# A change to a kernel

A Trainium2 kernel in Tile. Each change is traced through the code before it is run; then its result is given, and at the end why.

## The inputs

From the reference program:

~~~python
D_MODEL = 1024
BATCH = 1
SEQ = 512
DEPTH = 2
DEC_BATCH = 1
DEC_SEQ = 256
PAST_LEN = 128
N_EVEN = (DEPTH + 1) // 2
N_ODD = DEPTH // 2
HY_WIDTH = D_MODEL // 2
HY_SHORT = 3
HY_EMB = 33
HY_BANDS = (HY_EMB - 1) // 2
HY_FILT = 64
HY_INNER = 2
HY_MAX_DECAY = math.log(1e-2) / 0.3
HY_MIN_DECAY = math.log(1e-2) / 1.5
MLA_HEADS = 8
MLA_NOPE = 64
MLA_ROPE = 32
MLA_V = 64
MLA_Q_RANK = 384
MLA_KV_RANK = 256
ROPE_THETA = 10000.0
Q_BLOCK = 128
EVEN_IN = 3 * HY_WIDTH + MLA_Q_RANK + MLA_KV_RANK + MLA_ROPE
EVEN_MIX = HY_WIDTH + MLA_HEADS * MLA_V
CF_WIDTH = D_MODEL // 2
CF_KERNEL = 31
POOL_WIDTH = D_MODEL // 2
POOL_WINDOWS = (2, 4, 8, 16)
POOL_GROUP = POOL_WIDTH // len(POOL_WINDOWS)
ODD_IN = 2 * CF_WIDTH + POOL_WIDTH
ODD_MIX = CF_WIDTH + POOL_WIDTH
D_FF = 4 * D_MODEL
DN_ALPHA = (2 * DEPTH) ** 0.25
DN_BETA = (8 * DEPTH) ** -0.25
LN_EPS = 1e-5
RMS_EPS = 1e-6
kernel_name = 'hyena_mla_conformer_pool_deepnorm_encoder'
_first_inputs = setup_inputs
~~~

The reference program's inputs, by name, type and shape:

~~~text
x_prompt: float32 [1, 512, 1024]
x_sample: float32 [1, 256, 1024]
ev_w_in: float32 [1, 1024, 2208]
hy_conv_w: float32 [1, 3, 1536]
hy_conv_b: float32 [1, 1536]
hy_filt_w1: float32 [1, 33, 64]
hy_filt_b1: float32 [1, 64]
hy_filt_w_inner: float32 [1, 2, 64, 64]
hy_filt_b_inner: float32 [1, 2, 64]
hy_filt_freq: float32 [1, 64]
hy_filt_w_out: float32 [1, 64, 1024]
hy_skip: float32 [1, 512]
mla_q_norm: float32 [1, 384]
mla_w_uq: float32 [1, 384, 768]
mla_kv_norm: float32 [1, 256]
mla_w_ukv: float32 [1, 256, 1024]
ev_w_out: float32 [1, 1024, 1024]
od_w_in: float32 [1, 1024, 1536]
od_b_in: float32 [1, 1536]
cf_dw_w: float32 [1, 31, 512]
cf_dw_b: float32 [1, 512]
cf_ln_g: float32 [1, 512]
cf_ln_b: float32 [1, 512]
pool_w: float32 [1, 4, 128, 128]
pool_scale: float32 [1, 512]
od_w_out: float32 [1, 1024, 1024]
od_b_out: float32 [1, 1024]
ln1_g: float32 [2, 1024]
ln1_b: float32 [2, 1024]
mlp_w1: float32 [2, 1024, 4096]
mlp_w2: float32 [2, 4096, 1024]
ln2_g: float32 [2, 1024]
ln2_b: float32 [2, 1024]
~~~

## The kernel

This version passes the check below. Parts that the changes do not touch are left out, as marked.

~~~python
import math
from contextlib import ExitStack
import numpy as np
import concourse.bass as bass
import concourse.tile as tile
from concourse import mybir
from concourse.masks import make_identity
F32 = mybir.dt.float32
F32R = mybir.dt.float32r
AF = mybir.ActivationFunctionType
ALU = mybir.AluOpType
AX = mybir.AxisListType
P = 128
D = 1024
KD = D // P
LP, LS = 512, 256
T = LP + LS
NT = T // P
SEQS = ((0, LP), (LP, LS))
# ... lines 20 to 28 left out
RC1 = 6.28125
RC2 = float(np.float32(TWO_PI - RC1))
RMAGIC = 12582912.0
# ... lines 32 to 56 stand in the diff
C_BI, C_DW, C_DB, C_CG, C_CBB, C_PS = 57, 69, 193, 197, 201, 205
NCOL = 209
def _feature_units(w):
# ... lines 60 to 67 left out
def _constants():
# ... lines 69 to 71 left out
    decay = np.zeros((8, P, 512), f)
# ... lines 73 to 75 left out
    for s, (off, L) in enumerate(SEQS):
# ... lines 77 to 81 left out
        dec = (np.exp((-t * dl).astype(f).astype(np.float64)) / L).astype(f)
        for e in range(2):
            for j in range(L // 256):
                decay[n] = dec[e::2][128 * j : 128 * j + 128]
                n += 1
        decay[6 + s] = dec[0::2][:128]
        decay[6 + s, 0] = 0.0
# ... lines 89 to 92 left out
        for e in range(2):
            tt = (2 * np.arange(h) + e)[:, None]
            th = np.pi * ((2 * k + 1) * tt % (4 * L)) / (2 * L)
# ... lines 96 to 104 left out
    for off, L in SEQS:
# ... lines 106 to 118 left out
        for off, L in SEQS:
# ... lines 120 to 182 left out
class _Encoder:
    def __init__(self, tc, d, outs):
        self.tc, self.nc, self.d, self.outs = tc, tc.nc, d, outs
        self.n = self.nw = 0
        self.nraw = {}
    def pool(self, name, bufs=1, side=None, space=None, reuse="tile"):
# ... lines 189 to 191 left out
        if space is not None:
# ... lines 193 to 196 left out
    def t(self, pool, shape, tag, dt=F32, bufs=None):
        self.n += 1
        kw = {} if bufs is None else {"bufs": bufs}
        return pool.tile(shape, dt, tag=tag, name=f"{tag}_{self.n}", **kw)
    def bank(self, use):
        tags = use if self.paired else {"a": "as", "b": "bo"}[use]
        return self.t(self.psum, [P, 512], tags[self.turn(use) % len(tags)], bufs=2)
    def bank2(self, tag):
        return self.t(self.psum, [P, 512], tag, bufs=2)
# ... lines 206 to 208 left out
    def hi(self, dst, src, eng="act"):
        if eng == "act":
            self.nc.scalar.activation(dst, src, AF.Copy)
        elif eng == "pool":
            self.nc.gpsimd.tensor_copy(dst, src)
        else:
            self.nc.vector.tensor_copy(dst, src)
    def lo(self, dst, src, hi, eng="dve"):
        e = self.nc.vector if eng == "dve" else self.nc.gpsimd
        e.tensor_tensor(out=dst, in0=src, in1=hi.bitcast(F32), op=ALU.subtract)
    def split(self, h, l, src, he="act", le="dve"):
        self.hi(h, src, he)
        self.lo(l, src, h, le)
    def ring(self):
        self.nw += 1
        return self.rings[self.nw % len(self.rings)]
    def raw(self, pool):
        return self.t(pool, [P, 1024], "raw", bufs=self.nraw[pool])
    def weights(self, src, n=1024, le="dve"):
        with self.tc.high_priority():
            pool = self.ring()
            raw = self.raw(pool)
            self.nc.sync.dma_start(raw[:, :n], src)
            h = self.t(pool, [P, 1024], "wh", F32R)
# ... lines 233 to 250 stand in the diff
        mm(out, a[0], b[1], start=False, stop=False)
        mm(out, a[1], b[0], start=False, stop=stop)
    def col(self, c):
# ... lines 254 to 259 left out
    def feature_tile(self, out, wu, x, off, n):
        wh, wl = (w.rearrange("p (k m) -> p k m", k=KD) for w in wu)
        for k in range(KD):
            xs = [q[:, k % 4, off : off + n] for q in x[k // 4]]
            self.mm3(out, (wh[:, k], wl[:, k]), xs, k == 0, k == KD - 1)
    def quads(self, pool, tag="quad"):
        return [
            tuple(self.t(pool, [P, 4, T], tag, F32R) for _ in range(2)) for _ in range(2)
        ]
    def run(self):
        tc = self.tc
        with self.pool("cp") as self.cp, self.pool("dr", space=bass.MemoryType.DRAM) as self.dr:
# ... lines 272 to 277 left out
            with self.pool("mx", 4, side="right") as mx:
                mix = self.even_mixer(mx)
                tok = tail.enter_context(self.pool("tok"))
                rb = tail.enter_context(self.pool("rb", 3))
                self.rings, self.nraw[rb], self.nw = [ra, ra, rb, rb, rb], 1, 4
                xs = ExitStack()
                xp = xs.enter_context(self.pool("xp", 4))
# ... lines 285 to 295 stand in the diff
                    xp2 = rs.enter_context(self.pool("xp2", 4, side="right"))
# ... lines 297 to 303 stand in the diff
        self.ident = self.t(cp, [P, P], "ident")
        make_identity(nc, self.ident)
        self.load_cols(cp, 0, C_BI)
        self.ones = self.t(cp, [P, P], "ones", F32R)
        nc.scalar.activation(self.ones, self.ident, AF.Copy, scale=0.0, bias=1.0)
    def ln_rows(self, pool, r):
        rows = [self.t(pool, [P, D], f"row{j}") for j in range(2)]
        for j, v in enumerate(rows):
            self.nc.sync.dma_start(v, self.d["rows"][r + j : r + j + 1, :].to_broadcast([P, D]))
        return rows
    def newton(self, out, var, tmp, eng):
        nc = self.nc
        eng.tensor_tensor(out=tmp, in0=out, in1=out, op=ALU.mult)
        nc.vector.tensor_tensor(out=tmp, in0=tmp, in1=var, op=ALU.mult)
        nc.vector.tensor_scalar(out=tmp, in0=tmp, scalar1=-0.5, scalar2=1.5, op0=ALU.mult, op1=ALU.add)
        nc.vector.tensor_tensor(out=out, in0=out, in1=tmp, op=ALU.mult)
    def rstd(self, mv, st):
# ... lines 321 to 326 left out
        nc.vector.tensor_scalar(out=v, in0=v, scalar1=LN_EPS, scalar2=None, op0=ALU.add)
# ... lines 328 to 334 left out
        nc.vector.tensor_scalar(out=t, in0=t, scalar1=-0.5, scalar2=1.5, op0=ALU.mult, op1=ALU.add)
        nc.vector.tensor_tensor(out=r, in0=r, in1=t, op=ALU.mult)
    def stats(self, t, pool):
# ... lines 338 to 340 left out
        for c in range(2):
            nc.vector.bn_stats(st[:, c], self.acc[t][:, c * 512 : c * 512 + 512])
        self.rstd(mv, [st])
        return mv
    def layer_norm(self, t, rows, pool, xq, bank):
        nc = self.nc
        acc, mv = self.acc[t], self.stats(t, pool)
        (g, b), mean, r, nb = rows, mv[:, 0:1], mv[:, 2:3], mv[:, 3:4]
        halves = [slice(h * 512, h * 512 + 512) for h in range(2)]
        fast = halves if FT[6 * self.site + t] == "d" else halves[1:]
        for sl in fast:
            nc.vector.scalar_tensor_tensor(
                out=acc[:, sl], in0=acc[:, sl], scalar=mean, in1=g[:, sl], op0=ALU.subtract, op1=ALU.mult
            )
        if len(fast) == 1:
            nc.vector.tensor_scalar(out=nb, in0=mean, scalar1=r, scalar2=-1.0, op0=ALU.mult, op1=ALU.mult)
            v = acc[:, halves[0]]
            nc.scalar.activation(v, v, AF.Identity, bias=nb, scale=r)
            nc.gpsimd.tensor_tensor(out=v, in0=v, in1=g[:, halves[0]], op=ALU.mult)
            nc.gpsimd.tensor_tensor(out=v, in0=v, in1=b[:, halves[0]], op=ALU.add)
        for sl in fast:
            nc.vector.scalar_tensor_tensor(
                out=acc[:, sl], in0=acc[:, sl], scalar=r, in1=b[:, sl], op0=ALU.mult, op1=ALU.add
            )
        if xq is None:
            for sl in halves:
                nc.sync.dma_start(self.outs[t][:, sl], acc[:, sl])
        if xq is None:
            return
        for h in (1, 0):
            ps = self.bank(bank)
            for j in range(4):
                k = 4 * h + j
                nc.tensor.transpose(ps[:, j * P : j * P + P], acc[:, k * P : k * P + P], self.ident)
            src = ps.rearrange("p (j t) -> p j t", j=4)
            self.split(xq[h][0][:, :, t * P : t * P + P], xq[h][1][:, :, t * P : t * P + P], src)
    def proj_part(self, ps, mix, t, ws, kps, first, last):
        for i, kp in enumerate(kps):
            for j in range(2):
                k = 2 * kp + j
                a = [q[:, k % 4, t * P : t * P + P] for q in mix[k // 4]]
                b = [w[:, j * 512 : j * 512 + 512] for w in ws[kp]]
                self.mm3(ps, a, b, first and i + j == 0, last and i == len(kps) - 1 and j == 1)
    def proj_add(self, ps, t, c):
# ... lines 385 to 392 stand in the diff
        nc = self.nc
        xq = self.quads(xp)
        for c in range(2):
            ws = self.proj_weights("w_eo", c, range(4))
            for t in range(NT):
                nc.sync.dma_start(self.acc[t][:, c * 512 : c * 512 + 512], self.d["xtok"][t][:, c * 512 : c * 512 + 512])
            if c == 1:
                rows = self.ln_rows(lp, 0)
            for t in range(NT):
                ps = self.bank("b")
                self.proj_part(ps, mix, t, ws, range(4), True, True)
                self.proj_add(ps, t, c)
# ... lines 405 to 408 left out
        return xq
    def out_proj_odd(self, odd, xp, lp):
        self.site = 2
# ... lines 412 to 426 stand in the diff
                self.layer_norm(t - LAG, rows, lp, xq, "b")
        norm(1)
        nx = [(4, 1), (5, 1), (4, 0), (5, 0)]
        for i, (t, c) in enumerate(nx):
            if i == 2:
                ws = self.proj_weights("w_oo", 0, (2, 3, 0, 1))
            full(t, c)
            u = 4 - LAG + i
            if u < 4:
                self.layer_norm(u, rows, lp, xq, "b")
# ... lines 437 to 443 stand in the diff
        H = T // 2
        add, sub = ALU.add, ALU.subtract
        with self.pool("ml") as mp:
            def raw_tile():
                return self.t(mp, [P, 1024], "mraw", bufs=RB)
            def up(ms):
                sq, wus = {}, {}
                for off, n in GRP:
                    for m in ms:
                        if m not in sq:
                            wus[m] = self.weights(w1[m])
                            sq[m] = self.t(mp, [P, T], "sq", bufs=SQB)
                        ps = self.bank2("a")
# ... lines 457 to 461 left out
            def halves(tag, src, n=T):
                v = [self.t(mp, [P, n], tag + q, F32R, bufs=2) for q in "hl"]
                self.split(*v, src)
                return [[q[:, i : i + H] for q in v] for i in range(0, n, H)]
            def tt(o, a, b, op, eng=nc.gpsimd):
                eng.tensor_tensor(out=o, in0=a, in1=b, op=op)
            def operands(a, b):
# ... lines 469 to 471 left out
                tt(s[:, :H], a[:, H:], b[:, H:], add, ve[0])
                tt(s[:, H:], s[:, :H], a[:, :H], sub, ve[1])
                tt(a[:, H:], a[:, :H], a[:, H:], sub, ve[2])
                o["A11"], o["S3"] = halves("oa", a)
                o["S1"], o["S2"] = halves("os", s)
                o["A12"], o["A22"] = halves("ob", b)
                tt(b[:, :H], b[:, :H], s[:, H:], sub, ve[3])
                (o["S4"],) = halves("o4", b[:, :H], H)
                return o
            def moving(e):
                def load(c, h):
                    with self.tc.high_priority():
# ... lines 484 to 494 left out
                with self.tc.high_priority():
                    tt(b11, b12, b11, sub)
                    t2 = raw_tile()
# ... lines 498 to 511 left out
            def products(e, ops):
                w = moving(e)
                u = [self.t(mp, [P, 512], f"u{j}") for j in range(3)]
                def product(name):
                    b, pss = next(w), [self.bank2(g) for g in "sbo"]
# ... lines 517 to 531 left out
                if e == 0:
                    for t in range(NT):
                        nc.gpsimd.tensor_scalar(
                            out=self.acc[t], in0=self.acc[t], scalar1=ALPHA, scalar2=None, op0=ALU.mult
                        )
                p1 = product("A11")
                for v, ps in zip(u, p1):
                    nc.scalar.activation(v, ps, AF.Copy)
                if "1" in MU:
                    into(0, 0, p1)
                else:
                    into(0, 0, u, "pool")
                p6 = product("S2")
                if "2" in MU:
                    into(0, 1, p1)
# ... lines 547 to 556 left out
                pss = product("S1")
                into(0, 1, pss)
                into(1, 1, pss)
# ... lines 560 to 566 left out
            for i in (0, 2):
                ops.append(operands(*up(tiles[0][i : i + 2])))
            for e in range(NE - 1):
                down = products(e, ops)
                ops, hid = [], {}
                for i, m in enumerate(tiles[e + 1]):
                    (sq,) = up((m,))
                    if e == NE - 2:
                        hid[m] = [q for q in zip(*halves("oa" if i < 2 else "ob", sq))]
# ... lines 576 to 583 stand in the diff
            else:
                xq = None
            rows = [raw_tile() for _ in range(2)]
            for j, v in enumerate(rows):
                nc.sync.dma_start(v, self.d["rows"][row + j : row + j + 1, :].to_broadcast([P, D]))
            e = NE - 1
            ws = [[self.weights(w2[c, 2 * e + j]) for j in range(2)] for c in range(2)]
            for t in range(NT):
                for c in range(2):
                    ps = self.bank("b")
                    for k in range(4):
                        a = [q[t // 3][:, t % 3 * P : t % 3 * P + P] for q in hid[4 * e + k]]
                        b = [w[:, (k % 2) * 512 : (k % 2) * 512 + 512] for w in ws[c][k // 2]]
                        self.mm3(ps, a, b, k == 0, k == 3)
                    accumulate(t, c, ps)
                self.layer_norm(t, rows, mp, xq, "a")
            return xq
# ... lines 601 to 612 stand in the diff
                    self.load_x(x, eb)
                self.mla_in(x, eb, sp, wu, self.filter_net(eb, sp))
            with self.pool("s2") as sp:
                for tag in S2.split():
                    if tag == "x0":
# ... lines 618 to 625 stand in the diff
        with self.pool("at") as ap:
            self.paired = True
            self.attention(ap, mix[1])
# ... lines 629 to 637 stand in the diff
            ld = self.nc.sync.dma_start(st, self.d["xT"][k, :, :LP])
            if k == AHEAD:
                self.ahead = ld
            self.split(x[k // 4][0][:, k % 4, :LP], x[k // 4][1][:, k % 4, :LP], st)
        for k in range(0, KD, 2):
            st = self.buf(eb).rearrange("p (k t) -> p k t", k=2)
            self.nc.sync.dma_start(st, self.d["xT"][k : k + 2, :, LP:].rearrange("k p t -> p k t"))
            h, l = (q[:, k % 4 : k % 4 + 2, LP:] for q in x[k // 4])
            self.split(h, l, st)
    def filter_net(self, gp, sp):
        nc, d = self.nc, self.d
        self.mats = [None, None]
        h = [self.buf(gp)[:, :n] for off, n in SEQS]
        for v, (off, n) in zip(h, SEQS):
            nc.sync.dma_start(v, d["feats"][:, off : off + n])
        fw = self.buf(gp)[:, : 3 * P].rearrange("p (i m) -> p i m", i=3)
        nc.sync.dma_start(fw, d["filt_w"])
        fb = self.t(sp, [P, 3], "fb")
        freq = self.col(C_FI + 3)
        nc.vector.tensor_scalar(out=fb, in0=self.cols[:, C_FI : C_FI + 3], scalar1=freq, scalar2=None, op0=ALU.mult)
        for i in range(3):
            arg = self.t(sp, [P, T], "fa", bufs=2)
            for v, (off, n) in zip(h, SEQS):
                ps = self.bank("b")
                nc.tensor.matmul(ps[:, :n], fw[:, i], v, start=True, stop=True)
                nc.scalar.activation(arg[:, off : off + n], ps[:, :n], AF.Identity, bias=fb[:, i : i + 1], scale=freq)
            n = self.t(sp, [P, T], "fn", bufs=1)
            nc.vector.tensor_scalar(out=n, in0=arg, scalar1=1.0 / TWO_PI, scalar2=RMAGIC, op0=ALU.mult, op1=ALU.add)
            nc.vector.tensor_scalar(out=n, in0=n, scalar1=RMAGIC, scalar2=None, op0=ALU.subtract)
            nc.vector.scalar_tensor_tensor(out=arg, in0=n, scalar=-RC1, in1=arg, op0=ALU.mult, op1=ALU.add)
            nc.vector.scalar_tensor_tensor(out=arg, in0=n, scalar=-RC2, in1=arg, op0=ALU.mult, op1=ALU.add)
            nc.vector.tensor_scalar(out=arg, in0=arg, scalar1=-3.1415925, scalar2=3.1415925, op0=ALU.max, op1=ALU.min)
            if i < 2:
                h = [self.buf(gp)[:, :n] for off, n in SEQS]
            for v, (off, n) in zip(h, SEQS):
# ... lines 673 to 678 left out
                a = a.rearrange("p (t e) -> p e t", e=2)
                self.hi(v, a)
# ... lines 681 to 701 stand in the diff
        m = [self.t(pool, [P, 2, n], f"m{s}{e}{q}", F32R) for q in "hl"]
# ... lines 703 to 709 stand in the diff
        fo = self.fo
        self.G = []
        i = 0
        for s, (off, L) in enumerate(SEQS):
            nj = L // 256
            hs, hd = {}, {}
            sk = self.buf(gp)[0:1, :]
            nc.sync.dma_start(sk, d["skip"])
            for e in range(2):
                for j in range(nj):
                    col = off + e * (L // 2) + j * P
                    a = self.h3[:, col : col + P]
                    dec2 = dec = self.decay(sp, i)
                    i += 1
                    if e == 0 and j == 0:
                        dec2 = self.decay(sp, 6 + s)
                    kk = []
                    for q in range(2):
                        ps = self.bank("b")
                        for c in range(2):
                            nc.tensor.matmul(ps, a, fo[q][c], start=c == 0, stop=c == 1)
                        kv = self.tmp(sp)
                        nc.vector.tensor_tensor(out=kv, in0=ps, in1=(dec, dec2)[q], op=ALU.mult)
                        kk.append(kv)
                    for name, op, dst in (("s", ALU.add, hs), ("d", ALU.subtract, hd)):
                        v = self.tmp(sp)
                        nc.gpsimd.tensor_tensor(out=v, in0=kk[0], in1=kk[1], op=op)
                        if name == "s" and e == 0 and j == 0:
                            nc.vector.scalar_tensor_tensor(
                                out=v[0:1, :], in0=sk, scalar=1.0 / L, in1=v[0:1, :], op0=ALU.mult, op1=ALU.add
                            )
                        hh, hl = (self.buf(gp, F32R) for _ in range(2))
                        self.split(hh, hl, v)
                        dst[e, j] = (hh, hl)
                    yield
            self.mats[s] = [self.matrix(gp, s, e, e, sp) for e in range(2)]
# ... lines 746 to 757 stand in the diff
                ps = self.bank("b")
                mh, ml = self.mats[s][e]
                for j in range(nj):
                    a = [m[:, f, j, kt * P : kt * P + P] for m in (mh, ml)]
                    self.mm3(ps, a, src[e, j], j == 0, j == nj - 1)
# ... lines 763 to 776 stand in the diff
        for tag in S1.split():
            self.t(sp, [P, T], tag, bufs={"sv": 2, "fn": 1, "fa": 2, "ck": 2, "cq": 3}[tag])
        todo = []
        def save(i, v):
            h = self.t(sp, [P, T], "sv", bufs=2)
            self.split(h.bitcast(F32R), v.bitcast(F32R), v)
            for q in range(2):
                nc.sync.dma_start(self.spill[q][:, i], (h, v)[q])
        def squares(ss, sq, first, last):
            with self.tc.high_priority():
                for ps, (off, n) in zip(ss, SEQS):
                    for q in range(2):
                        nc.tensor.matmul(
                            ps[:, :n], self.ones, sq[q][:, off : off + n],
                            start=first and q == 0, stop=last and q == 1,
                        )
        def finish(cf, c0, i0, cnt, ss):
            rs = self.t(sp, [P, T], "fn")
            var = self.t(sp, [P, T], "fa", bufs=2)
            for ps, (off, n) in zip(ss, SEQS):
                nc.vector.tensor_scalar(
                    out=var[:, off : off + n], in0=ps[:, :n], scalar1=1.0 / (cnt * P), scalar2=RMS_EPS,
                    op0=ALU.mult, op1=ALU.add,
# ... lines 800 to 809 left out
        tab = {off: self.buf(eb)[:, :n] for off, n in SEQS}
        for off, n in SEQS:
            nc.sync.dma_start(tab[off], d["ropetab"][2][:, off : off + n])
        st = self.buf(eb)[:, :P]
# ... lines 814 to 819 left out
        for off, n in SEQS:
            ps = self.bank("a")
            self.feature_tile(ps[:, :n], wu, x, off, n)
            nc.vector.tensor_tensor(out=kr[:, off : off + n], in0=ps[:, :n], in1=tab[off][:, :n], op=ALU.mult)
        self.split(kh, kl, kr)
        def rope_key():
            ko = [self.t(sp, [P, T], "sqh", F32R, bufs=2), self.t(sp, [P, T], "sql", F32R, bufs=2)]
            for off, n in SEQS:
                ps = self.bank("a")
                nc.tensor.matmul(ps[:, :n], sel, kh[:, off : off + n], start=True, stop=False)
                nc.tensor.matmul(ps[:, :n], sel, kl[:, off : off + n], start=False, stop=True)
                self.split(*(v[:, off : off + n] for v in ko), ps[:, :n])
            for q in range(2):
                nc.sync.dma_start(self.spill[q][:, 5], ko[q].bitcast(F32))
        for c0, i0, cnt, tag in groups:
            cf = [self.t(sp, [P, T], tag, bufs=cnt) for i in range(cnt)]
            ss = [self.bank("b") for _ in SEQS]
            for i in range(cnt):
                with self.tc.issue_after(self.ahead.ins) if i0 + i == 0 else ExitStack():
                    wu = self.weights(d["w_mla"][i0 + i], le="pool" if WM[i0 + i] == "p" else "dve")
                for off, n in SEQS:
                    ps = self.bank("a")
                    self.feature_tile(ps[:, :n], wu, x, off, n)
# ... lines 843 to 845 left out
                next(side, None)
                if late:
                    squares(*late.pop())
                if todo:
                    finish(*todo.pop())
                sh = self.t(sp, [P, T], "sqh", F32R, bufs=2)
                sl = self.t(sp, [P, T], "sql", F32R, bufs=2)
# ... lines 853 to 855 left out
                self.lo(sl, sq, sh)
                late.append((ss, (sh, sl), i == 0, i == cnt - 1))
            todo.append((cf, c0, i0, cnt, ss))
        squares(*late.pop())
# ... lines 860 to 866 stand in the diff
            w = [self.col(C_CW + 12 * j + m) for j in range(3)]
            for s, (off, n) in enumerate(SEQS):
                ps = self.bank("a")
                self.feature_tile(ps[:, :n], wu, x, off, n)
                v = dst[s]
                nc.scalar.activation(v, ps[:, :n], AF.Identity, bias=self.col(C_CB + m), scale=w[1])
                nc.vector.scalar_tensor_tensor(
# ... lines 874 to 880 stand in the diff
                nc.vector.scalar_tensor_tensor(
                    out=v[:, : n - 1], in0=ps[:, 1:n], scalar=w[2], in1=v[:, : n - 1], op0=ALU.mult, op1=ALU.add
                )
        def gates():
            for c in range(4):
                unit(c, [self.x0[c][:, off : off + n] for off, n in SEQS])
                yield
# ... lines 888 to 894 stand in the diff
                for _ in range(2):
                    next(side, None)
            z.append([])
            for s in range(2):
                zc = conv[s][1]
                nc.gpsimd.tensor_tensor(out=zc, in0=zc, in1=conv[s][2], op=ALU.mult)
                z[c].append(zc)
        for _ in side:
            pass
        self.zT = []
        for s, (off, L) in enumerate(SEQS):
            zt = {}
            for e in range(2):
                for j in range(L // 256):
                    ps = self.bank("b")
                    for c in range(4):
                        src = z[c][s].rearrange("p (t e) -> p e t", e=2)[:, e, j * P : j * P + P]
                        nc.tensor.transpose(ps[:, c * P : c * P + P], src, self.ident)
                    zh, zl = (self.buf(eb, F32R) for _ in range(2))
                    self.split(zh, zl, ps)
                    zt[e, j] = (zh, zl)
            self.zT.append(zt)
# ... lines 917 to 958 stand in the diff
            pss = [self.bank("a") for c in range(4)]
            for e in range(2):
                for c, ps in enumerate(pss):
                    n = 0
                    for kt in range(nj):
                        for f in range(2):
                            a = [y[:, c * P : c * P + P] for y in Y[s][kt][2 * e + f]]
                            b = [m[:, f, kt] for m in inv[e]]
                            self.mm3(ps[:, e * h : e * h + h], a, b, n == 0, n == 2 * nj - 1)
                            n += 1
            for c, ps in enumerate(pss):
                x0 = self.x0[c][:, off : off + L].rearrange("p (t e) -> p e t", e=2)
                V.tensor_tensor(out=x0, in0=x0, in1=ps[:, :L].rearrange("p (e t) -> p e t", e=2), op=ALU.mult)
                src = self.x0[c][:, off : off + L]
                self.split(mix[0][:, c, off : off + L], mix[1][:, c, off : off + L], src)
    def attention(self, ap, mix):
# ... lines 975 to 982 left out
        for r in range(2):
            tb = self.t(ap, [P, T], f"tab{r}")
            nc.sync.dma_start(tb, d["ropetab"][r])
            tab.append(tb)
# ... lines 987 to 990 left out
        def prep(hd):
            p, o = hd // 2, hd % 2
            if o == 0:
                w[p] = self.weights(d["w_qk"][p], le="pool" if p or QW[0] == "p" else "dve")
                wk = [v[:, 768:].rearrange("p (k m) -> p k m", k=2) for v in w[p]]
                for off, n in SEQS:
                    ps = self.bank("a")
# ... lines 998 to 1031 left out
        V = [self.t(ap, [P, NT, 4, 192], f"V{q}", F32R) for q in range(2)]
        for t in range(NT):
# ... lines 1034 to 1037 left out
            src = ps.rearrange("p (j o n) -> p j o n", j=4, o=2)
# ... lines 1039 to 1045 left out
        for hd in range(8):
# ... lines 1047 to 1056 left out
            if p < 3:
                d0, dr = (self.t(self.dr, [1, T], n, bufs=2) for n in ("r0", "rd"))
# ... lines 1059 to 1065 left out
                nc.sync.dma_start(rb[64 * o : 64 * o + 64], dr.to_broadcast([64, T]))
            if o == 1:
                if p < 3:
                    nc.gpsimd.tensor_tensor(out=op, in0=op, in1=rb, op=ALU.mult)
                for off, L in ((0, T),) if p < 3 else SEQS:
# ... lines 1071 to 1074 left out
                    self.split(*(m[:, p, off : off + L] for m in mix), o_)
    def attend(self, ap, V, K, q, dg, op, rs, p, o, off, L):
        nc = self.nc
        t0 = off // P
        po = self.bank("o")
        for j in range(t0, t0 + L // P):
            ps = self.bank("b")
# ... lines 1082 to 1089 left out
            v = [w[:, j, p, 64 * o : 64 * o + P] for w in V]
# ... lines 1091 to 1094 left out
    def odd_mixer(self, x, xp, o2):
        nc, d = self.nc, self.d
        self.load_cols(o2, C_BI, NCOL)
        co = [[self.t(o2, [P, n], f"co{s}{j}") for s, (_, n) in enumerate(SEQS)] for j in range(4)]
        def norm(s):
            self.conformer_norm(o2, [c[s] for c in co], s, mix[0])
        with self.pool("od", side="right") as op:
            hp, df = [], {}
            for step in ORDER.split():
# ... lines 1104 to 1121 stand in the diff
            for c in range(2):
                v = self.t(op, [P, 512], "sg", bufs=2)
                nc.sync.dma_start(v, d["rows"][8:9, c * 512 : c * 512 + 512].to_broadcast([P, 512]))
                nc.scalar.activation(v, v, AF.Copy, scale=1.0 / ALPHA)
                bo.append(v)
            def bias(c, ts):
                with self.tc.issue_after(end.ins):
                    for t in ts:
# ... lines 1130 to 1146 stand in the diff
            nc.gpsimd.memset(hp[:, :PADC], 0.0)
            nc.gpsimd.memset(hp[:, PADC + n :], 0.0)
            pa, pg = (self.bank("a" if j else "b") for _ in range(2))
            self.feature_tile(pa[:, :n], wa, x, off, n)
            self.feature_tile(pg[:, :n], wg, x, off, n)
            sg = self.t(op, [P, 512], "sg", bufs=2)
            nc.scalar.activation(sg[:, :n], pg[:, :n], AF.Sigmoid, bias=self.col(C_BI + 2 * j + 1))
            nc.vector.scalar_tensor_tensor(
                out=hp[:, PADC : PADC + n], in0=pa[:, :n], scalar=self.col(C_BI + 2 * j), in1=sg[:, :n],
                op0=ALU.add, op1=ALU.mult,
# ... lines 1157 to 1166 stand in the diff
        for k in range(nv, CK):
            if k == nv:
                nc.scalar.activation(c2, hp[:, k : k + n], AF.Copy, scale=w(k))
            else:
                c3 = self.t(op, [P, 512], "c3", bufs=2)[:, :n]
                nc.scalar.activation(c3, hp[:, k : k + n], AF.Copy, scale=w(k))
                nc.gpsimd.tensor_tensor(out=c2, in0=c2, in1=c3, op=ALU.add)
        for k in range(1, nv):
            v = acc if k < NA[s][j] else c2
            last = nc.vector.scalar_tensor_tensor(
                out=v, in0=hp[:, k : k + n], scalar=w(k), in1=v, op0=ALU.mult, op1=ALU.add
            )
        nc.vector.tensor_tensor(out=co, in0=acc, in1=c2, op=ALU.add)
        return last
    def conformer_norm(self, op, co, s, mix):
        nc = self.nc
        off, L = SEQS[s]
# ... lines 1184 to 1190 stand in the diff
            nc.vector.bn_stats(st[:, t], ps)
        self.rstd(mv, [st[:, t] for t in range(nq)])
        nb = mv[:, 3 * nq :]
        mean = mv[:, : 2 * nq].rearrange("p (n c) -> p n c", c=2)[:, :, 0]
        self.last = nc.vector.scalar_tensor_tensor(
            out=nb, in0=mean, scalar=-1.0, in1=mv[:, 2 * nq : 3 * nq], op0=ALU.mult, op1=ALU.mult
        )
        for t, ps in enumerate(pss):
            v = self.t(op, [P, 512], "nv", bufs=4)
# ... lines 1200 to 1206 stand in the diff
            nc.scalar.activation(si[:, :L], ps[:, :L], AF.Silu, scale=self.col(C_CG + j), bias=self.col(C_CBB + j))
            self.split(mix[0][:, j, off : off + L], mix[1][:, j, off : off + L], si[:, :L])
    def pool_in(self, op, x, g):
        nc, d = self.nc, self.d
        PD = 8
        W = T + 3 * PD
# ... lines 1213 to 1219 stand in the diff
            o = off + PD * (1 + i)
            nc.scalar.activation(u[:, o : o + n], ps[:, :n], AF.Identity, bias=self.col(C_BI + 8 + g))
        rc = self.t(op, [P, T], "rcn", bufs=1)
# ... lines 1223 to 1225 left out
        for lv in range(g + 1):
            a, b = sh[lv]
            nlo, nhi = lo + a, hi - b
            nx = self.t(op, [P, W], "ws", bufs=2)
            nc.gpsimd.tensor_tensor(
                out=nx[:, nlo:nhi], in0=cur[:, nlo - a : nhi - a], in1=cur[:, nlo + b : nhi + b], op=ALU.add
# ... lines 1232 to 1234 left out
        for i, (off, n) in enumerate(SEQS):
            o = off + PD * (1 + i)
            nc.gpsimd.tensor_tensor(out=df[:, off : off + n], in0=cur[:, o : o + n], in1=rc[:, off : off + n], op=ALU.mult)
            end = nc.gpsimd.tensor_tensor(out=df[:, off : off + n], in0=df[:, off : off + n], in1=u[:, o : o + n], op=ALU.subtract)
        return df, end
    def pool_out(self, op, df, g, mix):
# ... lines 1241 to 1244 left out
        for off, n in SEQS:
            ps = self.bank2("o")
            nc.tensor.matmul(ps[:, :n], self.wp[:, g], df[:, off : off + n], start=True, stop=True)
            h, l = (m[:, g, off : off + n] for m in mix)
            sc = self.col(C_PS + g)
            nc.scalar.activation(h, ps[:, :n], AF.Copy, scale=sc)
            nc.vector.scalar_tensor_tensor(
                out=l, in0=ps[:, :n], scalar=sc, in1=h.bitcast(F32), op0=ALU.mult, op1=ALU.subtract
            )
def kernel(**inputs):
# ... lines 1255 to 1262 left out
    outs = []
# ... lines 1264 to 1270 left out
~~~

## The check

Each version is built for the chip and then run in the instruction-level simulator with its race detector on. The run must end, and the outputs must be finite and agree with the reference within bounds. A version can fail by a data race, a semaphore race, a deadlock, NaN or inf, wrong values, a read of memory that it has not written, or a refusal by the build. The simulator fills memory that was never written with NaN and refuses most reads of bytes that still belong to an earlier tile. Tile gives a tile its slot at its first write; tiles of one tag take their slots in the order in which the code first writes them, while other ready work may be reordered; a deadlock over slots is found when the kernel is built.

## Change 1, to the kernel above

~~~diff
--- before.py
+++ after.py
@@ -32,25 +32,27 @@
 LAG = 3
 FOI = 1
 AHEAD = 4
-NZ = 16
+NZ = 4
 MU = '12'
 MS = 'dddd'
 RB = 5
 SB = 1
 SQB = 3
+OW = 'pdpdppdp'
+PW = "dddd"
 FT = 'hhhhhdhdhhhdhhdhhdhhhhhd'
 WM = 'pddddd'
-WH = 'ddppdpddppdd'
+WH = 'dddddpddppdd'
 GC = '000000100000'
 QW = 'pd'
-YL = 'ddddpddpdddd'
-PM = 'dpdpdpdpdpdpdpdpdpdpdpppdpdpdpdpdpdp'
 ZL = "dddddd"
 S1 = "sv fn fa ck cq"
-S2 = "x0 tp zc0 zc1"
+S2 = "x0 tp zc zc1"
 ORDER = "C0 C1 C2 P3 C3 P2 P1 P0"
 NV = ((20, 20, 22, 23), (23, 23, 23, 23))
 NA = ((40, 40, 40, 40), (40, 40, 40, 40))
+CT = ['oooo', '----']
+NB = 1
 LOW = 0
 GRP = ((0, 384), (384, 384))
 C_CW, C_CB, C_QN, C_KN, C_FI = 0, 36, 48, 51, 53
@@ -233,18 +235,6 @@
             l = self.t(pool, [P, 1024], "wl", F32R)
             self.split(h[:, :n], l[:, :n], raw[:, :n], le=le)
         return h, l
-    def presplit(self, name, src):
-        v = self.t(self.dr, [2, P, 1024], "ps")
-        for q, w in enumerate(self.weights(src)):
-            self.nc.sync.dma_start(v[q], w.bitcast(F32))
-        self.ready[name] = v
-    def load_ready(self, name):
-        with self.tc.high_priority():
-            pool = self.ring()
-            w = [self.t(pool, [P, 1024], g, F32R) for g in ("wh", "wl")]
-            for q, v in enumerate(w):
-                self.nc.sync.dma_start(v.bitcast(F32), self.ready[name][q])
-        return w
     def mm3(self, out, a, b, start, stop):
         mm = self.nc.tensor.matmul
         mm(out, a[0], b[0], start=start, stop=False)
@@ -285,11 +275,7 @@
                 self.acc = [self.t(tok, [P, D], f"acc{t}") for t in range(NT)]
                 with self.pool("l1") as lp:
                     x = self.out_proj_even(mix, xp, lp)
-            d = self.d
-            later = [(("w_oi", i), d["w_oi"][i]) for i in range(12)]
-            later += [(("w_oo", c, kp), d["w_oo"][c, kp]) for c in range(2) for kp in (2, 3, 0, 1)]
-            self.ready = {}
-            x = self.mlp(0, x, 2, xp, later)
+            x = self.mlp(0, x, 2, xp)
             with ExitStack() as rs:
                 with self.pool("o2") as o2:
                     odd = self.odd_mixer(x, xp, o2)
@@ -297,7 +283,7 @@
                     with self.pool("l2") as lp:
                         x = self.out_proj_odd(odd, xp2, lp)
                 xs.close()
-                self.mlp(1, x, 6, None, [])
+                self.mlp(1, x, 6, None)
             tail.close()
     def setup(self):
         nc, cp = self.nc, self.cp
@@ -385,8 +371,6 @@
         av = self.acc[t][:, c * 512 : c * 512 + 512]
         self.nc.vector.scalar_tensor_tensor(out=av, in0=av, scalar=ALPHA, in1=ps, op0=ALU.mult, op1=ALU.add)
     def proj_weights(self, name, c, kps):
-        if name == "w_oo":
-            return {kp: self.load_ready((name, c, kp)) for kp in kps}
         return {kp: self.weights(self.d[name][c, kp]) for kp in kps}
     def out_proj_even(self, mix, xp, lp):
         self.site = 0
@@ -412,15 +396,15 @@
         mix, ws, pss, norm = odd
         xq = self.quads(xp)
         rows = self.ln_rows(lp, 4)
+        for t, ps in enumerate(pss):
+            self.proj_part(ps, mix, t, ws, (0, 1), False, True)
+            self.proj_add(ps, t, 0)
+        ws = self.proj_weights("w_oo", 1, (2, 3, 0, 1))
+        done = []
         def full(t, c):
             ps = self.bank("b")
             self.proj_part(ps, mix, t, ws, (2, 3, 0, 1), True, True)
             self.proj_add(ps, t, c)
-        for t, ps in enumerate(pss):
-            self.proj_part(ps, mix, t, ws, (0, 1), False, True)
-            self.proj_add(ps, t, 0)
-        full(3, 0)
-        ws = self.proj_weights("w_oo", 1, (2, 3, 0, 1))
         for t in range(4):
             full(t, 1)
             if t >= LAG:
@@ -437,7 +421,7 @@
         for t in (4, 5):
             self.layer_norm(t, rows, lp, xq, "b")
         return xq
-    def mlp(self, l, x, row, xp, later):
+    def mlp(self, l, x, row, xp):
         nc = self.nc
         w1, w2 = self.d[f"w1_{l}"], self.d[f"w2_{l}"]
         self.site = 1 + 2 * l
@@ -576,8 +560,6 @@
                     elif i % 2:
                         ops.append(operands(prev, sq))
                     prev = sq
-                    if later:
-                        self.presplit(*later.pop(0))
                     next(down)
             if xp:
                 xq = self.quads(xp)
@@ -601,12 +583,12 @@
     def even_mixer(self, mx):
         nc, d = self.nc, self.d
         x = self.quads(mx)
+        self.quarters = []
         self.spill = [self.t(self.dr, [P, 6, T], f"spill{q}") for q in "hl"]
         with self.pool("eb") as eb:
             self.h3 = self.t(eb, [P, T], "f3", F32R)
             for kt in range(3):
-                for q in range(4):
-                    self.t(eb, [P, 512], f"g{kt}{q}")
+                self.big(eb, f"g{kt}")
             with self.pool("s1") as sp:
                 wu = self.weights(d["w_mla"][5])
                 with self.tc.high_priority():
@@ -618,8 +600,10 @@
                         self.x0 = [self.t(sp, [P, T], f"x0{c}") for c in range(4)]
                     elif tag == "tp":
                         self.tmp(sp)
+                    elif tag == "zc":
+                        self.big(sp, "zc", 3)
                     else:
-                        self.t(sp, [P, 512 if tag == "zc0" else 256], tag, bufs={"zc0": 8, "zc1": 4}[tag])
+                        self.t(sp, [P, 256], tag, bufs=4)
                 gates = self.hyena_in(x, eb, sp, self.filter_freq(eb, sp))
                 mix = self.quads(mx)
                 self.hyena_freq(eb, sp, mix[0], gates)
@@ -629,9 +613,15 @@
             self.paired = False
         return mix
     def tmp(self, sp):
-        return self.t(sp, [P, 512], "tp", bufs=5)
+        return self.t(sp, [P, 512], "tp", bufs=4)
+    def big(self, pool, tag, bufs=1):
+        return self.t(pool, [P, 4, 512], tag, bufs=bufs)
     def buf(self, pool, dt=F32):
-        return self.t(pool, [P, 512], "zy", dt, bufs=NZ)
+        if not self.quarters:
+            v = self.big(pool, "zy", NZ)
+            self.quarters = [v[:, i] for i in range(4)]
+        v = self.quarters.pop(0)
+        return v if dt == F32 else v.bitcast(dt)
     def load_x(self, x, eb):
         for k in range(KD):
             st = self.buf(eb)
@@ -681,21 +671,22 @@
                 self.lo(v[64:], a[64:], v[64:])
             if i == FOI:
                 self.dec = {}
+                g = [self.big(gp, f"g{kt}") for kt in range(3)]
                 for n, j in enumerate((0, 6, 1, 2, 3)):
-                    self.dec[j] = self.decay(gp, j, f"g{n // 4}{n % 4}")
-                self.fo = [[self.t(gp, [P, 512], f"g2{2 * c + q}", F32R) for q in range(2)] for c in range(2)]
+                    self.dec[j] = self.decay(gp, j, g[n // 4][:, n % 4])
+                self.fo = [[g[2][:, 2 * c + q].bitcast(F32R) for q in range(2)] for c in range(2)]
                 for c, v in enumerate(self.fo):
                     raw = self.buf(gp)
                     nc.sync.dma_start(raw, d["filt_o"][:, c * 512 : c * 512 + 512])
                     self.split(*v, raw)
             yield
-    def decay(self, pool, j, tag=None):
-        if not tag and j in self.dec:
+    def decay(self, pool, j, v=None):
+        if v is None and j in self.dec:
             return self.dec[j]
-        v = self.t(pool, [P, 512], tag) if tag else self.tmp(pool)
+        v = self.tmp(pool) if v is None else v
         self.nc.sync.dma_start(v, self.d["decay"][j])
         return v
-    def matrix(self, pool, s, e, src, sp):
+    def matrix(self, pool, s, e, src, sp, le="pool"):
         L = SEQS[s][1]
         nj = L // 256
         n = nj * L // 2
@@ -703,7 +694,7 @@
         for f in range(2):
             raw = self.tmp(sp)[:, :n]
             self.nc.sync.dma_start(raw, self.d[f"mat{s}"][:, src, f * n : f * n + n])
-            self.split(m[0][:, f], m[1][:, f], raw, "act", "pool")
+            self.split(m[0][:, f], m[1][:, f], raw, "act", le)
         return [v.rearrange("p f (j k) -> p f j k", j=nj) for v in m]
     def filter_freq(self, gp, sp):
         nc, d = self.nc, self.d
@@ -746,12 +737,11 @@
             yield
             self.G.append([])
             for kt in range(nj):
-                self.G[s].append(self.freq(s, kt, hs, hd, lambda q: self.t(gp, [P, 512], f"g{2 * s + kt}{q}"), sp))
+                self.G[s].append(self.freq(s, kt, hs, hd, self.big(gp, f"g{2 * s + kt}"), sp))
                 yield
     def freq(self, s, kt, c_in, s_in, out, sp):
         nc = self.nc
         nj = SEQS[s][1] // 256
-        r = []
         for f, src in ((0, c_in), (1, s_in)):
             pss = []
             for e in range(2):
@@ -763,14 +753,13 @@
                 pss.append(ps)
             odd = self.tmp(sp)
             nc.scalar.activation(odd, pss[1], AF.Copy)
-            lo_, mi_ = out(2 * f), out(2 * f + 1)
+            lo_, mi_ = out[:, 2 * f], out[:, 2 * f + 1]
             nc.vector.tensor_tensor(out=lo_, in0=pss[0], in1=odd, op=ALU.add)
             if f == 0:
                 nc.vector.tensor_tensor(out=mi_, in0=pss[0], in1=odd, op=ALU.subtract)
             else:
                 nc.vector.tensor_tensor(out=mi_, in0=odd, in1=pss[0], op=ALU.subtract)
-            r += [lo_, mi_]
-        return r
+        return out
     def mla_in(self, x, eb, sp, wu, side):
         nc, d = self.nc, self.d
         groups = ((C_QN, 0, 3, "cq"), (C_KN, 3, 2, "ck"))
@@ -860,7 +849,7 @@
         finish(*todo.pop())
     def hyena_in(self, x, eb, sp, side):
         nc, d = self.nc, self.d
-        tmp = [lambda: self.t(sp, [P, 512], "zc0", bufs=8), lambda: self.t(sp, [P, 256], "zc1", bufs=4)]
+        zv = [self.big(sp, "zc", 3) for _ in range(2)]
         z = []
         def unit(m, dst):
             wu = self.weights(d["w_hy"][m], le="pool" if WH[m] == "p" else "dve")
@@ -874,7 +863,7 @@
                     out=v[:, 1:n], in0=ps[:, : n - 1], scalar=w[0], in1=v[:, 1:n], op0=ALU.mult, op1=ALU.add
                 )
                 if GC[m] == "1":
-                    c3 = self.t(sp, [P, 512], "zc0", bufs=8)[:, : n - 1]
+                    c3 = zv[s][:, 0, : n - 1]
                     nc.scalar.activation(c3, ps[:, 1:n], AF.Copy, scale=w[2])
                     nc.gpsimd.tensor_tensor(out=v[:, : n - 1], in0=v[:, : n - 1], in1=c3, op=ALU.add)
                     continue
@@ -888,7 +877,10 @@
         for c in range(4):
             conv = [{}, {}]
             for br in (1, 2):
-                v = [self.t(eb, [P, n], f"ze{s}", bufs=2) if c == 0 else tmp[s]() for s, (_, n) in enumerate(SEQS)]
+                if c == 0:
+                    v = [self.t(eb, [P, n], f"ze{s}", bufs=2) for s, (_, n) in enumerate(SEQS)]
+                else:
+                    v = [zv[br - 1][:, c], self.t(sp, [P, LS], "zc1", bufs=4)]
                 unit(4 * br + c, v)
                 for s in range(2):
                     conv[s][br] = v[s]
@@ -917,42 +909,37 @@
         return gates()
     def hyena_freq(self, gp, sp, mix, gates):
         nc, d = self.nc, self.d
-        tt = lambda e, o, a, b, op: e.tensor_tensor(out=o, in0=a, in1=b, op=op)
-        V, G_ = nc.vector, nc.gpsimd
+        V = nc.vector
+        tt = lambda o, a, b, op: V.tensor_tensor(out=o, in0=a, in1=b, op=op)
+        slot = (0, 3, 2, 1)
         Y, first = [{}, {}], []
-        for s, (off, L) in enumerate(SEQS):
-            for kt in range(L // 256):
-                zr, zm, sr, sm = self.freq(
-                    s, kt, self.zT[s], self.zT[s],
-                    lambda q: self.t(sp, [P, 512], "zc0", bufs=8), sp,
-                )
-                gr, gm, br, bm = self.G[s][kt]
-                yy, u = [], 2 * s + kt
-                for a, b, g, q in ((zr, sr, gr, br), (zm, sm, gm, bm)):
-                    p1 = self.tmp(sp)
-                    p2 = self.tmp(sp)
-                    E = [V if c == "d" else G_ for c in PM[12 * u + 6 * len(yy) :][:6]]
-                    tt(E[0], p1, a, g, ALU.mult)
-                    tt(E[1], p2, b, q, ALU.mult)
-                    tt(E[2], p1, p1, p2, ALU.subtract)
-                    tt(E[3], a, a, q, ALU.mult)
-                    tt(E[4], b, b, g, ALU.mult)
-                    tt(E[5], a, a, b, ALU.add)
-                    yy.append((p1, a, b))
-                (ya, wa, t1), (yb, wb, t2) = yy
-                outs = []
-                for o, a, b, op in (
-                    (t1, ya, yb, ALU.add), (t2, wa, wb, ALU.subtract),
-                    (gr, ya, yb, ALU.subtract), (gm, wa, wb, ALU.add),
-                ):
-                    tt(V, o, a, b, op)
-                    yh, yl = (self.buf(gp, F32R) for _ in range(2))
-                    self.split(yh, yl, o, "act", "pool" if YL[4 * u + len(outs)] == "p" else "dve")
-                    outs.append((yh, yl))
-                Y[s][kt] = outs
-                next(gates)
-            first.append(self.matrix(gp, s, 0, 2, sp))
+        def transform(s, kt):
+            return self.freq(s, kt, self.zT[s], self.zT[s], self.big(sp, "zc", 3), sp)
+        def products(s, kt, z, w):
+            g = self.G[s][kt]
+            re, im = slice(0, 2), slice(2, 4)
+            tt(w[:, re], z[:, re], g[:, re], ALU.mult)
+            tt(w[:, im], z[:, im], g[:, im], ALU.mult)
+            tt(w[:, re], w[:, re], w[:, im], ALU.subtract)
+            tt(z[:, re], z[:, re], g[:, im], ALU.mult)
+            tt(z[:, im], z[:, im], g[:, re], ALU.mult)
+            tt(w[:, im], z[:, re], z[:, im], ALU.add)
+            yh = self.big(gp, "zy", NZ).bitcast(F32R)
+            yl = z.bitcast(F32R)
+            for sl, op in ((re, ALU.add), (im, ALU.subtract)):
+                tt(z[:, sl], w[:, ::2], w[:, 1::2], op)
+                self.split(yh[:, sl], yl[:, sl], z[:, sl])
+            Y[s][kt] = [(yh[:, i], yl[:, i]) for i in slot]
+        z = [transform(0, kt) for kt in range(2)]
+        for kt in range(2):
+            next(gates)
+            products(0, kt, z[kt], self.big(sp, "zc", 3))
+        first.append(self.matrix(gp, 0, 0, 2, sp, "dve"))
         next(gates)
+        next(gates)
+        z = transform(1, 0)
+        products(1, 0, z, self.big(gp, "zy", NZ))
+        first.append(self.matrix(gp, 1, 0, 2, sp, "dve"))
         for s, (off, L) in enumerate(SEQS):
             h, nj = L // 2, L // 256
             inv = [first[s], self.mats[s][1]]
@@ -1104,18 +1091,18 @@
                 j = int(step[1])
                 if step[0] == "C":
                     hp.append(self.conformer_tile(op, x, j))
-                    last = self.conv(op, co[j][0], hp[j][0], j, 0, self.bank2("o"))
+                    last = self.conv(op, co[j][0], hp[j][0], j, 0)
                 else:
                     df[j], end = self.pool_in(op, x, j)
             mix = self.quads(xp)
             for g in (3, 2, 1, 0):
                 self.pool_out(op, df[g], g, mix[1])
-            pair = self.bank2("s")
-            with self.tc.issue_after(end.ins), self.tc.high_priority(LOW):
-                self.conv(op, co[0][1], hp[0][1], 0, 1, pair[:, :LS])
+            for j in range(NB):
+                with self.tc.issue_after(end.ins), self.tc.high_priority(LOW):
+                    self.conv(op, co[j][1], hp[j][1], j, 1)
             norm(0)
             ws = self.proj_weights("w_oo", 0, (2, 3, 0, 1))
-            pss = [self.bank2(g) for g in "bob"]
+            pss = [self.bank("b") for t in range(4)]
             for t, ps in enumerate(pss):
                 self.proj_part(ps, mix, t, ws, (2, 3), True, False)
             bo = []
@@ -1130,17 +1117,15 @@
                         v = self.acc[t][:, c * 512 : c * 512 + 512]
                         nc.gpsimd.tensor_tensor(out=v, in0=v, in1=bo[c], op=ALU.add)
             bias(0, range(4))
-            for j in range(1, 4):
-                if j == 2:
-                    pair = self.bank2("s")
-                with self.tc.issue_after(self.last.ins):
-                    self.conv(op, co[j][1], hp[j][1], j, 1, pair[:, j % 2 * LS : j % 2 * LS + LS])
+            for j in range(NB, 4):
+                with self.tc.issue_after(end.ins if j < 1 else self.last.ins):
+                    self.conv(op, co[j][1], hp[j][1], j, 1)
             bias(1, range(NT))
             bias(0, range(4, NT))
         return mix, ws, pss, norm
     def conformer_tile(self, op, x, j):
         nc, d = self.nc, self.d
-        wa, wg = (self.load_ready(("w_oi", 2 * j + i)) for i in range(2))
+        wa, wg = (self.weights(d["w_oi"][2 * j + i], le="pool" if OW[2 * j + i] == "p" else "dve") for i in range(2))
         hps = []
         for i, (off, n) in enumerate(SEQS):
             hp = self.t(op, [P, n + 2 * PADC], f"hp{i}", bufs=4)
@@ -1157,10 +1142,11 @@
             )
             hps.append(hp)
         return hps
-    def conv(self, op, co, hp, j, s, acc):
+    def conv(self, op, co, hp, j, s):
         nc = self.nc
         n = SEQS[s][1]
         w = lambda k: self.col(C_DW + CK * j + k)
+        acc = self.bank2(CT[s][j])[:, :n] if CT[s][j] != "-" else co
         nc.scalar.activation(acc, hp[:, :n], AF.Identity, scale=w(0), bias=self.col(C_DB + j))
         c2 = self.t(op, [P, n], f"c2{s}", bufs=(2, 3)[s])
         nv = NV[s][j]
@@ -1184,7 +1170,7 @@
         nq = L // P
         st = self.t(op, [P, 4, 6], "st")
         mv = self.t(op, [P, 16], "mv")[:, : 4 * nq]
-        pss, nt = [self.bank2(g) for g in "aaso"[:nq]], []
+        pss, nt = [self.bank("a") for t in range(nq)], []
         for t, ps in enumerate(pss):
             for j in range(4):
                 nc.tensor.transpose(ps[:, j * P : j * P + P], co[j][:, t * P : t * P + P], self.ident)
@@ -1200,7 +1186,7 @@
             nc.scalar.activation(v, ps, AF.Identity, bias=nb[:, t : t + 1], scale=mv[:, 2 * nq + t : 2 * nq + t + 1])
             nt.append(v)
         for j in range(4):
-            ps = self.bank2("a")
+            ps = self.bank("a")
             for t in range(nq):
                 nc.tensor.transpose(ps[:, t * P : t * P + P], nt[t][:, j * P : j * P + P], self.ident)
             si = self.t(op, [P, 512], "si", bufs=2)
@@ -1213,7 +1199,7 @@
         u = self.t(op, [P, W], "up", bufs=2)
         for a, b in ((0, PD), (PD + LP, 2 * PD + LP), (W - PD, W)):
             nc.gpsimd.memset(u[:, a:b], 0.0)
-        wu = self.load_ready(("w_oi", 8 + g))
+        wu = self.weights(d["w_oi"][8 + g], le="pool" if PW[g] == "p" else "dve")
         for i, (off, n) in enumerate(SEQS):
             ps = self.bank("a")
             self.feature_tile(ps[:, :n], wu, x, off, n)
~~~

### Trace

1. Hunks in order.
- Constants: `NZ` 16 to 4; `OW`, `PW`, `CT`, `NB` new; `WH` altered; `YL`, `PM` gone; `S2` uses `zc`.
- `presplit`, `load_ready` and `later` removed; weights reach SBUF through `weights`.
- `out_proj_odd`: four `pss` instead of three, `full(3, 0)` gone.
- `even_mixer`, `big`, `buf`: tags `g0..g2`, `zy`, `zc` become [P,4,512]; `tp` 5 to 4.
- `filter_net`, `decay`, `freq`: write into quarters of big tiles; `matrix` gets `le`.
- `hyena_in`: `zv` holds two big `zc` tiles.
- `hyena_freq`: products on pairs of quarters, all on VectorE, with a `slot` permutation.
- `odd_mixer`, `conv`, `conformer_norm`: PSUM tags chosen by `CT` and `bank`.

2. Are all names covered? `load_ready` had three callers: `proj_weights`, `conformer_tile`, `pool_in`. All now call `self.weights` on the same `d` entries that `later` used. `OW` has 8 letters for index 2*3+1=7, `PW` 4, `WH` 12. `self.quarters = []` stands before `load_x`. The two `mlp` calls match its new signature. Nothing dangles.

3. Does the new product algebra give the old outputs? `freq` fills `out` as zr, zm, sr, sm, and G as gr, gm, br, bm. `w[re] = z[re]*g[re]` is zr·gr, zm·gm; `w[im]` is sr·br, sm·bm; the subtraction gives ya, yb. Then z[re]=zr·br, zm·bm and z[im]=sr·gr, sm·gm, so `w[im]` = wa, wb. w is [ya, yb, wa, wb]. `w[:, ::2]` is (ya, wa) and `w[:, 1::2]` is (yb, wb). The add puts ya+yb in z[0] and wa+wb in z[1]; the subtract puts ya-yb in z[2] and wa-wb in z[3]. `slot = (0, 3, 2, 1)` yields ya+yb, wa-wb, ya-yb, wa+wb, which is the old `outs` order. The values agree.

4. In-place split: `yl = z.bitcast(F32R)`, so `lo` writes z's own bytes with z as in0, element for element. ScalarE reads z into `yh` first, and VectorE's `lo` reads `yh`, so the write follows that read through a tracked dependency. Both operands are fp32-sized; a two-input op has no 2-port mode by the Trainium skill's VectorE page, so the half-split hazard of single-source copies does not apply.

5. `zc`, 3 slots. `zv[0]`, `zv[1]` take two. Only m=6 has `GC` "1"; its scratch is quarter 0 of `zv[s]`, unused since c==0 goes to `ze`. `transform(0,0)` takes the third; `transform(0,1)` takes zv[1]'s slot after the gpsimd multiplies; w of `products(0,0)` takes zv[0]'s after the transposes into `zT`. w of `products(0,1)` replaces the first w; `transform(1,0)` replaces that. Live at the end: three z tiles. The seventh request would need a fourth, but w of `products(1,0)` comes from `zy`. It closes at exactly 3.

6. `zy`, 4 slots of 4 quarters. A big tile is released only when every quarter's reader is done. `load_x` takes 8+4=12 quarters, three bigs. `filter_net` takes h 2, fw 1, h 2, h 2, raw 2 = 9 in printed lines; `mla_in` prints 2+1. `filter_freq` for s=0 takes sk 1 and then 4×4=16 quarters that all live until `freq(0, ...)`. Do these 16 fit four bigs? Only if sk ends a big; otherwise they span five and the fifth waits on the first, whose readers come later. Printed total before sk is 12+3+9=24; three more (mod 4) from unprinted lines would align it. Lines 673 to 678 and 814 to 819 are left out and may call `buf` (for `sel` or `a`, for instance). The deciding count is not visible.

7. Given the aligned case, the rest of `zy`: after 17 quarters the index is 0 mod 4. s=1 takes sk and 8, ending at 1 mod 4. `zT` takes 12: A(3), B(4), C(1+3), D(1). `zT[0]` lies in A, B and C, and its transforms precede any new big, so A and B free; `yh` of products(0,0) and (0,1) take them. `transform(1,0)` frees C and D; w and the last `yh` take those. Four slots suffice, with a leftover of three unused quarters.

8. `g` tags, one slot each. Decays 0, 6, 1, 2 lie in g0, 3 in g1; all are read by i=3, before `freq` for s=0 rewrites g0 and g1. g2 holds `fo`, read last in the s=1 loop, before G for s=1 is written there. `self.mats[s]` slots m{s}0 are rewritten only after `transform` of the same s.

9. `tp` with 4: worst step is s=1, e=0, j=0: dec, dec2, kv, kv, then v. dec frees after the first multiply, dec2 after the second, both earlier in order. In `freq` only `odd` is held. No cycle. The gates generator is advanced 2+2=4 times for its 4 units, as before.

10. PSUM in the odd half: conv s=0 uses tag "o" with one accumulator at a time; s=1 accumulates in `co` in SBUF. `acc` is touched by ScalarE and VectorE only; GpSimd touches `c2` in SBUF. `norm(0)` takes 4 "a"/"s" banks, freed after the `nv` activations before the "j" banks. `pss` takes b and o twice each, and nothing requests those until `proj_add` frees them in order. Every t in 0..3 with c=0 now comes from `pss`, and t=4,5 from `nx`, so coverage is complete.

11. Weight rings: `ws` holds 4 of the ring's sets (2+3 by the five-entry ring); reload for c=1 follows all c=0 readers. The cadence shift from removing `presplit` is harmless.

12. Space: `s2` grows 24576+8192-16384-10240 = 6144 bytes per partition; `eb` is unchanged in bytes. The ring pool's sizes are in left-out lines, so the total cannot be formed.

13. Weighing: algebra, `zc`, `g`, `tp`, PSUM and weights all close. The riskiest new access is the quarter ring `self.quarters.pop(0)` in `buf`, whose 16 live quarters for s=0 need alignment; the products side closes by `self.big(gp, "zy", NZ)` coming after `transform(1, 0)`. The printed lines establish no fault; a slot deadlock and a space refusal remain residual. The exact sizing of `zc` at 3 and `zy` at 4 fits a layout that was counted. The forecast is a pass.

Verdict before the run: it passes the check (chance of passing: 72 in 100).

### Result

The version deadlocked.

~~~text
DeadlockException: Deadlock detected!
Tile zy_165_909 (needed by I-1134, InstDMACopy from kernel.py::708) is waiting for a slot of tag 'zy' of pool 'eb' (bufs=4); all of that tag's slots are held by zy_130_769, zy_137_788, zy_144_807, zy_158_890.
Tile o_197_1116 (needed by I-1117, InstMatmult from kernel.py::240) is waiting for a slot of tag 'o' of pool 'ps' (bufs=2); all of that tag's slots are held by o_184_1016, o_194_1098.
Tile b_198_1123 (needed by I-1124, InstMatmult from kernel.py::240) is waiting for a slot of tag 'b' of pool 'ps' (bufs=2); all of that tag's slots are held by b_185_1023, b_195_1105.
Tile wh_411_2454 (needed by I-2456, InstActivation from kernel.py::213) is waiting for a slot of tag 'wh' of pool 'ra' (bufs=2); all of that tag's slots are held by wh_345_2159, wh_362_2236.
Tile raw_566_3084 (needed by I-3085, InstDMACopy from kernel.py::233) is waiting for a slot of tag 'raw' of pool 'ra' (bufs=2); all of that tag's slots are held by raw_410_2452, raw_488_2768.
If the tiles on a line above must be live at the same time, raise bufs= for their tag or give some of them another tag.
  line 1253, in kernel: with tile.TileContext(nc, schedule_with_timeline_sim=True) as tc:
~~~

## Trying a fix

Step 6 of the trace: `sk` opens `zy_130`, so its 16 quarters run over `zy_137`, `zy_144` and `zy_158` into `zy_165`, with `NZ` 4. The `sk` of s=1, line 708, shares `zy_165`. `sk` must leave the quarters; `tp` has room and costs no space.

~~~diff
--- before.py
+++ after.py
@@ -705,5 +705,5 @@
             nj = L // 256
             hs, hd = {}, {}
-            sk = self.buf(gp)[0:1, :]
+            sk = self.tmp(sp)[0:1, :]
             nc.sync.dma_start(sk, d["skip"])
             for e in range(2):
~~~

With 24 quarters before it, s=0 now fills exactly four `zy` tiles, s=1 two, `zT` three. The products then need four live at most. The new load is on `tp`: `sk`, `dec`, `dec2` and one `kv` for s=1 make four, and `dec` is freed before the second `kv`. No pool grows. A fault hidden behind this deadlock, in the odd half, remains possible, but the counts close. Chance of passing: 77 in 100.

The patched version was refused by the build.

~~~text
DOES NOT COMPILE: [INTERNAL_ERROR] [NCC_INLA001] Unhandled exception with message: === BIR verification failed ===
Reason: Instruction output is consumed by FP32r matmult I-1950 but is not rounded to FP32r
Instruction: I-1552
Opcode: TensorTensor
Instruction Source: (TensorTensor: I-1552)Source Kernel "kernel:"File "kernel.py",line 757
Output index: 0
Argument AP:
Access Pattern: [[2048,128],[1,512]]
Offset: 0
Memory Location: {zc_270_1535}@SB<0,158080>(128x8192)#Internal DebugInfo: <zc_270_1535||[128, 4, 512]>
[cut]
~~~

### A second try, on top of the first

The first cause was right and its patch took: the deadlock is gone, and the build now shows a second fault. The message is cut; its head names I-1552, a TensorTensor at line 757, `lo_`, writing quarter 0 of `zc_270_1535` unrounded, while the FP32r matmult I-1950 reads that tile. `freq` fills `z` in F32, and `products` writes it in F32 again. `yl = z.bitcast(F32R)` then puts the rounded low part over those bytes, and `mm3` reads it through `Y`. The later rounding write does not clear the earlier writers. `yl` therefore needs a tile with only F32R writes. `g{2 * s + kt}` serves: after the four multiplies `G[s][kt]` is dead, and no bytes are added. Other printed F32R views of quarters get only rounded writes before their matmuls.

~~~diff
--- before.py
+++ after.py
@@ -926,5 +926,5 @@
             tt(w[:, im], z[:, re], z[:, im], ALU.add)
             yh = self.big(gp, "zy", NZ).bitcast(F32R)
-            yl = z.bitcast(F32R)
+            yl = self.big(gp, f"g{2 * s + kt}").bitcast(F32R)
             for sl, op in ((re, ALU.add), (im, ALU.subtract)):
                 tt(z[:, sl], w[:, ::2], w[:, 1::2], op)
~~~

Each `yl` becomes a fresh tile written only as F32R, just as `yh` is. It waits for the last multiply that reads `G[s][kt]`, which precedes it in the code, so one slot per `g` tag is enough; `z` is even released sooner. No tag grows. The residual risk is that the verifier judges bytes rather than tiles, or that a further fault stands behind the cut message, such as values or a race. Chance of passing: 79 in 100.

The patched version passed the check.

The check confirms both repairs together: the scheduler finds no cycle, and the build accepts `yl` in its own tile. The patched version was not run on a chip. It cures the fault for the check and keeps the change's large tiles. It gives up the in-place `yl` and one of the four `tp` slots while `sk` is held. "With 24 quarters before it" is the printed count; left-out lines stand behind it unseen. No other place needs mending.

## Why change 1 failed

A `zy` slot is taken at the first write and kept until the last use of all its quarters; this comes from the check and the message. In the earlier kernel, `sk` and each `hs`/`hd` buffer were separate slots, so a short-lived neighbour could not hold a larger tile or push the set into another.

The second fault has its own rule: the build refuses a tile that an FP32r matmul reads when a TensorTensor, as here, wrote its bytes unrounded, even if a rounding write replaces them before the matmul. The rule comes from the refusal. The earlier kernel took `yl` from `buf(gp, F32R)`, apart from the F32 operands.

On a chip. The build stops while the instructions are being ordered, so no program exists and nothing reaches a chip.

The trace in hindsight. Step 6 went wrong. It asked the right question and counted "12+3+9=24", but then set that count aside because "three more (mod 4) from unprinted lines would align it". An unseen helpful remainder was assumed, where the printed count pointed to the fault.

Step 4 looked at the in-place `yl` for order alone. The order it describes holds, but it did not ask whether the build accepts the F32 writes of `freq` and `products` to bytes that an FP32r matmul reads, and the build does not.

Step 7 worked only in the aligned case, so its statement that "Four slots suffice" does not describe this version. Step 13 called the layout "counted" although step 6 had said that the deciding count was not visible. Its sentence that the printed lines establish no fault passes over the count of 24, which pointed to one; the left-out lines kept that count from being proof until the message came. Step 5 miscounts in passing: `zc` gets seven requests (two for `zv`, three transforms, two `w`), so the one that goes to `zy` would have been the eighth; its conclusion of three slots does not depend on this. Steps 3 and 8 hold, and the patched version relies on step 8's account of the `g` tags.

To carry over. When single buffers become quarters of larger slots, find the offset at which each long-lived set starts and count the slots it spans, including a short-lived quarter such as `sk` taken just before. Where lines are left out, do not assume a remainder that helps; give the printed count its weight and say what stays open. When a tile is then reused in place, check also each write to a tile that an FP32r matmul reads, in any of its quarters: an unrounded one such as the TensorTensor here is refused.
